# A change to a kernel

A Trainium2 kernel in Tile. Each change is traced through the code before it is run; then its result is given, and at the end why.

## The inputs

From the reference program:

~~~python
D_MODEL = 1024
BATCH = 1
SEQ = 2048
DEPTH = 1
CHUNK = 64
N_LEFT_CHUNKS = 8
HEAD_DIM = 64
D_ATT = 3 * D_MODEL // 8
D_RET = 3 * D_MODEL // 8
D_CONV = D_MODEL - D_ATT - D_RET
D_MIX = D_ATT + D_CONV + D_RET
H_ATT = D_ATT // HEAD_DIM
H_RET = D_RET // HEAD_DIM
CONV_K = 31
REL_CLIP = 128
D_FF = 4 * D_MODEL
D_PLE = 256
ROPE_THETA = 10000.0
EPS = 1e-6
SPLIT_SIZES = [D_ATT, D_ATT, D_ATT, 2 * D_CONV, D_RET, D_RET, D_RET, D_RET]
D_IN = sum(SPLIT_SIZES)
kernel_name = "hymba_style_chunk_causal_hybrid_trunk"
_first_inputs = setup_inputs
_narrow_inputs = setup_inputs
~~~

The reference program's inputs, by name, type and shape:

~~~text
x: float32 [1, 2048, 1024]
p: float32 [1, 1, 2048, 256]
norm_mix_g: float32 [1, 1024]
w_in: float32 [1, 1024, 3200]
qn_g: float32 [1, 64]
kn_g: float32 [1, 64]
rel_bias: float32 [1, 6, 257]
conv_w: float32 [1, 31, 256]
conv_b: float32 [1, 256]
conv_ln_g: float32 [1, 256]
conv_ln_b: float32 [1, 256]
conv_pw_w: float32 [1, 256, 256]
conv_pw_b: float32 [1, 256]
ret_gn_g: float32 [1, 384]
w_o: float32 [1, 1024, 1024]
norm_ffn_g: float32 [1, 1024]
w1: float32 [1, 1024, 4096]
w2: float32 [1, 4096, 1024]
norm_ple_g: float32 [1, 1024]
w_pg: float32 [1, 1024, 1024]
w_ple: float32 [1, 256, 1024]
~~~

## The kernel

This version passes the check below. Parts that the changes do not touch are left out, as marked.

~~~python
import math
from contextlib import ExitStack
import numpy as np
import concourse.bass as bass
import concourse.tile as tile
from concourse import mybir
from concourse.masks import make_identity
from concourse._compat import with_exitstack
F32 = mybir.dt.float32
F32R = mybir.dt.float32r
AF = mybir.ActivationFunctionType
ALU = mybir.AluOpType
AX = mybir.AxisListType
P = 128
D = 1024
S = 2048
T = 512
NB = S // T
NT = T // P
KT = D // P
HD = 64
NH = 6
NPAIR = NH // 2
NTAP = 31
DC = 256
DFF = 4096
EPS = 1e-6
UNIT = 1024
HALF = 512
AHEAD = 1500
LATE = -2000
AT, RT = (2, 4, 6), (3, 5, 7)
@with_exitstack
def trunk(ctx, tc, a, out):
    nc = tc.nc
    V, A, G, PE = nc.vector, nc.scalar, nc.gpsimd, nc.tensor
    cpool = ctx.enter_context(tc.tile_pool(name="const", bufs=1))
    sp = ctx.enter_context(tc.tile_pool(name="sp", bufs=1))
    ps = ctx.enter_context(tc.tile_pool(name="ps", bufs=1, space=bass.MemoryType.PSUM))
    def ctile(name, shape, src=None, dt=F32):
        t = cpool.tile(shape, dt, tag=name, name=name)
        if src is not None:
            nc.sync.dma_start(t, src)
        return t
    def stile(tag, bufs, shape, name=None, dt=F32):
        return sp.tile(list(shape), dt, tag=tag, name=name or tag, bufs=bufs)
    def rawt(name):
        return stile("raw", 2, [P, UNIT], name)
    def whalf(name):
        return stile("w", 9, [P, 2, HALF], name, F32R)
    def big(name, slot):
        return stile(f"big{slot}", 1, [P, 8, T], name, F32R)
    def anat(name):
        return stile("anat", 4, [P, 512], name)
    def rnat(name):
        return stile("rnat", 4, [P, 512], name)
    def etmp(name):
        return stile("et", 4, [P, 256], name)
    def tmp(name, n):
        return stile("t", 4, [P, n], name)
    def kv(name, shape=(P, 512), dt=F32):
        return stile("kv", 17, shape, name, dt)
    def cv(name, dt=F32, n=T):
        return stile("cv", 5, [P, n], name, dt)
    def accb():
        return ps.tile([P, 512], F32, tag="acc", name="acc", bufs=2)
    def sb2(name):
        return ps.tile([P, 1024], F32, tag="s", name=name, bufs=2)
    def rbank(name):
        return ps.tile([P, 512], F32, tag="r", name=name, bufs=1)
    def pob(name):
        return ps.tile([P, NT, P], F32, tag="po", name=name, bufs=1)
    def f(t):
        return t.bitcast(F32)
# ... lines 75 to 77 left out
        with tc.high_priority(offset=AHEAD):
# ... lines 79 to 89 left out
    def wnat(srcs, n=HALF):
        ws = [w for s in srcs for w in wunit(s, n)]
        return lambda k: (ws[k][:, 0, :n], ws[k][:, 1, :n])
    def wstat(src):
        ws = wunit(src)
        return lambda k: tuple(ws[k // 4][:, i, (k % 4) * P : (k % 4) * P + P] for i in range(2))
    def mm3(o, x, y, start, stop):
        PE.matmul(o, x[0], y[0], start=start, stop=False)
        PE.matmul(o, x[0], y[1], start=False, stop=False)
        PE.matmul(o, x[1], y[0], start=False, stop=stop)
    def cost(n):
        return 3 * n / 2400.0
    def mm3s(o, x, y, start, stop):
        c = cost(o.shape[-1]) / 3
        PE.matmul(o, x[0], y[0], start=start, stop=False)
        yield c
        PE.matmul(o, x[0], y[1], start=False, stop=False)
        yield c
        PE.matmul(o, x[1], y[0], start=False, stop=stop)
    def gemm(items, nk, lag, lhs, rhs, n, evac):
        items = list(items)
        banks = {}
        for step in range((len(items) - 1) * lag + nk):
            for i, it in enumerate(items):
                k = step - i * lag
                if 0 <= k < nk:
                    if k == 0:
                        banks[i] = accb()
                    yield from mm3s(banks[i][:, :n], lhs(it, k), rhs(it, k), k == 0, k == nk - 1)
                    if k == nk - 1:
                        evac(it, banks.pop(i))
                    yield cost(n) / 3
    def tok(xh, xl, k0=0):
        return lambda t, k: (xh[:, k0 + k, t * P : t * P + P], xl[:, k0 + k, t * P : t * P + P])
    def stationary(w, nk, hi, lo, o):
        for k in range(nk):
            mm3(o, w(k), (hi(k), lo(k)), k == 0, k == nk - 1)
    def rstd(o, var, n):
        G.tensor_tensor(o, var, nhalf[:, :n], ALU.pow)
    def split_tr(b, hi, lo, scale):
        A.activation(hi, b, AF.Copy, scale=scale)
        V.scalar_tensor_tensor(lo, b, scale, f(hi), ALU.mult, ALU.subtract)
    def stat_steps(w, nk, hi, lo, o, n):
        for k in range(nk):
            yield from mm3s(o, w(k), (hi(k), lo(k)), k == 0, k == nk - 1)
            yield cost(n) / 3
    def sumsq(halves, junk, ss, t):
        for j in range(2):
            A.activation(junk[j], halves[j], AF.Square, scale=1.0 / 32.0, accum_out=ss[:, 2 * t + j : 2 * t + j + 1])
    def meansq(ss, c=0, n=NT):
        v = ss[:, : 2 * NT].rearrange("p (t j) -> p t j", j=2)[:, c : c + n]
        o = ss[:, 2 * NT + c : 2 * NT + c + n]
        V.scalar_tensor_tensor(o, v[:, :, 1], EPS, v[:, :, 0], ALU.add, ALU.add)
        return o
    def norm_tr(h, gidx, c, j, hi, lo):
        b = sb2("ntr")
        x = slice(c * 256, c * 256 + 256)
        for k in range(4):
            for i in range(2):
                PE.transpose(b[:, k * 256 + i * P : k * 256 + i * P + P], h[2 * c + i][j][:, k * P : k * P + P], ident)
        for k in range(4):
            g = ng[:, gidx, 4 * j + k : 4 * j + k + 1]
            split_tr(b[:, k * 256 : k * 256 + 256], hi[:, 4 * j + k, x], lo[:, 4 * j + k, x], g)
    def hstats(h, ss, t):
        junk = [tmp("junk", 512) for _ in range(2)]
        A.activation(junk[0], h[t][0], AF.Square, scale=1.0 / 32.0, accum_out=ss[:, 2 * t : 2 * t + 1])
        V.tensor_tensor_reduce(junk[1], h[t][1], h[t][1], 1.0 / D, 0.0, ALU.mult, ALU.add, ss[:, 2 * t + 1 : 2 * t + 2])
    cur = {}
    NFH = 3
    def xnorm(blk):
        xh, xl = big("xh", 0), big("xl", 1)
        cur["x"] = xh, xl
        tk = slice(blk * T, blk * T + T)
        ss = stile("xss", 1, [P, 40])
        def stats(t):
            x = [(anat if blk else rnat)("xs") for _ in range(2)]
            with tc.high_priority(offset=AHEAD):
                for j in range(2):
                    nc.sync.dma_start(x[j], a["x"][blk * T + t * P : blk * T + t * P + P, j * 512 : j * 512 + 512])
            sumsq(x, x, ss, t)
        for k in range(KT):
            raw = anat("xraw")
            with tc.high_priority(offset=AHEAD):
                nc.sync.dma_start(raw, a["xT"][k][:, tk])
            split_tr(raw, xh[:, k], xl[:, k], ng[:, 0, k : k + 1])
            yield
        for t in range(NT):
            stats(t)
            yield
        r = ss[:, 12:16]
        rstd(r, meansq(ss), NT)
        rk = ss[:, 16:40].rearrange("p (t n) -> p t n", n=NH)
        V.tensor_tensor(rk, kdec.unsqueeze(1).to_broadcast([P, NT, NH]),
                        r.unsqueeze(2).to_broadcast([P, NT, NH]), ALU.mult)
        cur["r"], cur["rk"] = r, rk
        yield
    def rbcast():
        b = rbank("rb")
        for t in range(NT):
            dg = stile("rk", 1, [P, P], "dg")
            V.tensor_scalar(dg, ident, cur["r"][:, t : t + 1], None, ALU.mult)
            PE.matmul(b[:, t * P : t * P + P], ones, dg, start=True, stop=True)
        R = cv("R")
        A.activation(R, b[:, :T], AF.Copy)
        return R
    def conv_proj(blk):
        xh, xl = cur["x"]
        hi, lo = (lambda k: xh[:, k]), (lambda k: xl[:, k])
        gls = []
        for c in range(2):
            if blk == 0:
                s = sb2("cvp")
            bank = lambda i: accb() if blk else s[:, i * 512 : i * 512 + 512]
            b = bank(0)
            w = lambda i: cur["w"][2 * c + i] if blk == 0 else wstat(a["wc"][2 * c + i])
            yield from stat_steps(w(0), KT, hi, lo, b, T)
            if c == 0:
                R = rbcast()
            sig = tmp("sig", T)
            V.tensor_tensor(sig, b, R, ALU.mult)
            A.activation(sig, sig, AF.Sigmoid)
            G.tensor_tensor(sig, sig, R, ALU.mult)
            gl = cv("gl", n=T + NTAP - 1)
            V.tensor_copy(gl[:, : NTAP - 1], hist[:, c])
            b = bank(1)
            yield from stat_steps(w(1), KT, hi, lo, b, T)
            V.tensor_tensor(gl[:, NTAP - 1 :], b, sig, ALU.mult)
            V.tensor_copy(hist[:, c], gl[:, T:])
            gls.append(gl)
        ys = []
        with tc.high_priority(offset=LATE):
            for c in range(2):
                gl = gls[c]
                y = cv("y")
                V.tensor_scalar(y, gl[:, :T], cw[:, c, 0:1], cvec[:, 0, c : c + 1], ALU.mult, ALU.add)
                for j in range(1, NTAP):
                    V.scalar_tensor_tensor(y, gl[:, j : j + T], cw[:, c, j : j + 1], y, ALU.mult, ALU.add)
                ys.append(y)
        cur["ys"] = ys
    def conv_mix():
        ys = cur["ys"]
        mh, ml = mix()
        b = sb2("cvt")
        b4 = b.rearrange("p (t n) -> p t n", n=DC)
        s6 = stile("s6", 1, [P, 40])
        for t in range(NT):
            for c in range(2):
                PE.transpose(b4[:, t, c * P : c * P + P], ys[c][:, t * P : t * P + P], ident)
            V.bn_stats(s6[:, 6 * t : 6 * t + 6], b4[:, t])
            V.bn_aggr(s6[:, 24 + 2 * t : 26 + 2 * t], s6[:, 6 * t : 6 * t + 6])
            if t % 2:
                yield
        mv = s6[:, 24:32].rearrange("p (t c) -> p t c", c=2)
        V.tensor_scalar(s6[:, 32:36], mv[:, :, 1], EPS, None, ALU.add)
        rstd(s6[:, 36:40], s6[:, 32:36], 4)
        z = [cv("z") for _ in range(2)]
        for t in range(NT):
            V.tensor_scalar(z[t // 2][:, (t % 2) * DC : (t % 2) * DC + DC], b4[:, t], s6[:, 24 + 2 * t : 25 + 2 * t],
                            s6[:, 36 + t : 37 + t], ALU.subtract, ALU.mult)
        yield
        pw = wnat([a["pw"]], DC)
        b2 = sb2("cvb")
        for t in range(NT):
            for c in range(2):
                PE.transpose(b2[:, c * 512 + t * P : c * 512 + t * P + P],
                             z[t // 2][:, (t % 2) * DC + c * P : (t % 2) * DC + c * P + P], ident)
            if t % 2:
                yield
        hl = []
        for c in range(2):
            A.activation(ys[c], b2[:, c * 512 : c * 512 + 512], AF.Silu,
                         bias=cvec[:, 2, c : c + 1], scale=cvec[:, 1, c : c + 1])
        for c in range(2):
            yh, yl = cv("yh", F32R), cv("yl", F32R)
            A.activation(yh, ys[c], AF.Copy)
            V.tensor_tensor(yl, ys[c], f(yh), ALU.subtract)
            hl.append((yh, yl))
        yield
        s = sb2("cpw")
        for c in range(2):
            b = s[:, c * 512 : c * 512 + 512]
            w = lambda k: tuple(x[:, c * P : c * P + P] for x in pw(k))
            for k in range(2):
                mm3(b, w(k), hl[k], k == 0, k == 1)
                yield
            bias = cvec[:, 3, c : c + 1]
            A.activation(mh[:, c], b, AF.Identity, bias=bias)
            V.scalar_tensor_tensor(ml[:, c], b, bias, f(mh[:, c]), ALU.add, ALU.subtract)
    def att_proj(p):
        xh, xl = cur["x"]
        r = cur["r"]
        nats = [None] * NT
        v = kv("v", (P, NT, P))
        cur["an", p], cur["v", p] = nats, v
        def evac(t, b):
            n = anat("an")
            raw, sq = etmp("qk"), etmp("sq")
            rt = r[:, t : t + 1]
            A.activation(raw, b[:, :256], AF.Copy, scale=rt)
            A.activation(v[:, t], b[:, 256:384], AF.Copy, scale=rt)
            A.activation(sq, raw, AF.Square)
            ss = stile("ass", 4, [P, 12])
            V.tensor_reduce(ss[:, 0:4], sq.rearrange("p (g d) -> p g d", d=HD), AX.X, ALU.add)
            V.tensor_scalar(ss[:, 4:8], ss[:, 0:4], 1.0 / HD, EPS, ALU.mult, ALU.add)
            rstd(ss[:, 8:12], ss[:, 4:8], 4)
            G.tensor_tensor(n.rearrange("p (g r d) -> p g r d", r=2, d=HD),
                            raw.rearrange("p (g d) -> p g d", d=HD).unsqueeze(2).to_broadcast([P, 4, 2, HD]),
                            ss[:, 8:12].unsqueeze(2).unsqueeze(3).to_broadcast([P, 4, 2, HD]), ALU.mult)
            nats[t] = n
        rhs = wnat(a["wa"][p], 384)
        yield from gemm(range(NT), KT, 4, tok(xh, xl), lambda t, k: rhs(k), 384, evac)
    def mix():
        if "m" not in cur:
            cur["m"] = big("mh", 2), big("ml", 3)
        return cur["m"]
    def att_mix(p):
        nats, v = cur["an", p], cur["v", p]
        kprev, vprev = kvc[p]
        q, k = [], []
        for j, gain in enumerate((qg, kg)):
            trb = sb2("qkT")
            for h in range(2):
                for t in range(NT):
                    PE.transpose(trb[:, h * 512 + t * P : h * 512 + t * P + P],
                                 nats[t][:, (2 * j + h) * P : (2 * j + h + 1) * P], ident)
                b = trb[:, h * 512 : h * 512 + 512]
                if j == 0:
                    qh, ql = kv("qh", dt=F32R), kv("ql", dt=F32R)
                    split_tr(b, qh, ql, gain[:, 0:1])
                    q.append((qh, ql))
                else:
                    kk = kv("k", dt=F32R)
                    A.activation(kk, b, AF.Copy, scale=gain[:, 0:1])
                    V.scalar_tensor_tensor(kk[HD:], b[HD:], gain[HD:, 0:1], f(kk)[HD:], ALU.mult, ALU.subtract)
                    k.append(kk)
                yield
        rs = stile("rs", 2, [P, 16])
        bias = []
        for h in range(2):
            bt = stile("bias", 2, [P, 640])
            with tc.high_priority(offset=200):
                nc.sync.dma_start(bt, a["bias"][2 * p + h])
            bias.append(bt)
        po = pob("po")
        def scores(t, h):
            x = slice(t * P, t * P + P)
            s = sb2("sc")
            c0 = t * P if kprev is not None else 512
            c1 = 512 + (t + 1) * P
            segs = [(k[h], 0, 512, c1 - 512)]
            if kprev is not None:
                segs.append((kprev[h], c0, c0, 512 - c0))
            for kk, ko, so, n in segs:
                for j in range(2):
                    PE.matmul(s[:, so : so + n], q[h][j][:, x], kk[:, ko : ko + n], start=(j == 0), stop=(j == 1))
            n = c1 - c0
            pt = tmp("pt", 640)
            nm = stile("nm", 3, [P, 1])
            V.tensor_tensor_reduce(pt[:, :n], s[:, c0:c1], bias[h][:, 640 - n :], -1.0, 3e38,
                                   ALU.add, ALU.min, nm[:, 0:1])
            A.activation(pt[:, :n], pt[:, :n], AF.Exp, bias=nm[:, 0:1], scale=-1.0,
                         accum_out=rs[:, 2 * t + h : 2 * t + h + 1])
            return s, pt, c0 // P, n // P
        def trans(t, h, s, pt, g0, nch):
            n = nch * P
            for c in range(nch):
                PE.transpose(s[:, c * P : c * P + P], pt[:, c * P : c * P + P], ident)
            pT = tmp("pT", 640)
            if h == 0:
                A.activation(pT[:, :n], s[:, :n], AF.Copy)
            else:
                V.tensor_copy(pT[:, :n], s[:, :n])
            return pT
        def values(t, h, pT, g0, nch):
            hr = slice(h * HD, h * HD + HD)
            for c in range(nch):
                g = g0 + c
                vv = vprev[:, g] if g < 4 else v[:, g - 4]
                PE.matmul(po[:, t, hr], pT[:, c * P : c * P + P], vv[:, hr], start=(c == 0), stop=(c == nch - 1))
                yield VW
        th = [(t, h) for t in range(NT) for h in range(2)]
        sc, pv = {}, None
        for i in range(2):
            sc[i] = scores(*th[i])
            yield
        for i in range(8):
            pT = trans(*th[i], *sc[i])
            yield TW
            if i < 6:
                sc[i + 2] = scores(*th[i + 2])
                yield VW
            if pv:
                yield from values(*pv)
            pv = (*th[i], pT, *sc.pop(i)[2:])
        yield from values(*pv)
        kvc[p] = k, v
        mh, ml = mix()
        o = tmp("o", 512).rearrange("p (t n) -> p t n", n=P)
        V.reciprocal(rs[:, 8:16], rs[:, 0:8])
        V.tensor_tensor(o.rearrange("p t (h d) -> p (t h) d", d=HD), po.rearrange("p t (h d) -> p (t h) d", d=HD),
                        rs[:, 8:16].unsqueeze(2).to_broadcast([P, 8, HD]), ALU.mult)
        yield
        b = sb2("oT")
        for t in range(NT):
            PE.transpose(b[:, t * P : t * P + P], o[:, t], ident)
        A.activation(mh[:, AT[p]], b[:, :T], AF.Copy)
        V.tensor_tensor(ml[:, AT[p]], b[:, :T], f(mh[:, AT[p]]), ALU.subtract)
        yield
    def ret_proj(blk, p):
        xh, xl = cur["x"]
        r, rk = cur["r"], cur["rk"]
        if p == 0:
            cs = cur["cs"] = stile("cs", 1, [P, NT, 96])
            with tc.high_priority(offset=200):
                nc.sync.dma_start(cs, a["rope"][blk])
        cs = cur["cs"]
        nats = [None] * NT
        cur["rn", p] = nats
        def evac(t, b):
            n = rnat("rn")
            raw, rb = etmp("rqk"), etmp("rb")
            rt = r[:, t : t + 1]
            A.activation(raw, b[:, :256], AF.Copy, scale=rt)
            for h in range(2):
                x = slice(256 + h * HD, 256 + h * HD + HD)
                A.activation(n[:, x], b[:, x], AF.Copy, scale=rk[:, t, 2 * p + h : 2 * p + h + 1])
            A.activation(n[:, 384:], b[:, 384:], AF.Copy, scale=rt)
            bc = lambda x, m: x.unsqueeze(1).to_broadcast([P, m, 32])
            r4 = raw.rearrange("p (g s d) -> p g s d", s=2, d=32)
            b4 = rb.rearrange("p (g s d) -> p g s d", s=2, d=32)
            V.tensor_tensor(b4[:, :, 0], r4[:, :, 1], bc(cs[:, t, 32:64], 4), ALU.mult)
            V.tensor_tensor(b4[:, :, 1], r4[:, :, 0], bc(cs[:, t, 64:], 4), ALU.mult)
            V.tensor_tensor(n[:, :256].rearrange("p (g d) -> p g d", d=32), raw.rearrange("p (g d) -> p g d", d=32),
                            bc(cs[:, t, :32], 8), ALU.mult)
            G.tensor_tensor(n[:, :256], n[:, :256], rb, ALU.add)
            nats[t] = n
        rhs = wnat(a["wr"][p])
        yield from gemm(range(NT), KT, 4, tok(xh, xl), lambda t, k: rhs(k), 512, evac)
    def ret_mix(p):
        nats = cur["rn", p]
        o = stile("ro", 1, [P, NT, P])
        for t in range(NT):
            A.activation(nats[t][:, 384:], nats[t][:, 384:], AF.Silu)
        for t in range(NT):
            n = nats[t]
            s = rbank("rs")
            for j in range(2):
                PE.transpose(s[:, j * P : j * P + P], n[:, j * P : j * P + P], ident)
            kT = stile("rk", 1, [P, P])
            at = stile("rat", 1, [P, 256])
            qT = stile("rq", 1, [P, P])
            A.activation(kT, s[:, P:256], AF.Copy)
            for h in range(2):
                hr = slice(h * HD, h * HD + HD)
                V.tensor_copy(qz[hr, h], s[hr, :P])
            A.activation(qT, s[:, :P], AF.Copy)
            yield 1.6
            PE.matmul(s[:, 256:], kT, qz.rearrange("p h n -> p (h n)"), start=True, stop=True)
            yield VW
            PE.matmul(s[:, P:256], n[:, P : 2 * P], n[:, 256:384], start=True, stop=True)
            V.tensor_tensor(at, s[:, 256:], rmask[:, 2 * p : 2 * p + 2].rearrange("p h n -> p (h n)"), ALU.mult)
            yield 1.4
            PE.matmul(s[:, :P], qT, st[p], start=True, stop=False)
            yield VW
            for h in range(2):
                hr = slice(h * HD, h * HD + HD)
                PE.matmul(s[:, hr], at[:, h * P : h * P + P], n[:, 256 + h * HD : 256 + h * HD + HD],
                          start=False, stop=(h == 1))
                yield VW
            A.activation(o[:, t], s[:, :P], AF.Copy)
            for h in range(2):
                hr = slice(h * HD, h * HD + HD)
                V.scalar_tensor_tensor(st[p][hr, hr], st[p][hr, hr], gstate[hr, p : p + 1],
                                       s[hr, P + h * HD : P + h * HD + HD], ALU.mult, ALU.add)
            g6 = stile("g6", 2, [P, 20])
            for h in range(2):
                V.bn_stats(g6[:, 6 * h : 6 * h + 6], o[:, t, h * HD : h * HD + HD])
                V.bn_aggr(g6[:, 12 + 2 * h : 14 + 2 * h], g6[:, 6 * h : 6 * h + 6])
            gv = g6[:, 12:16].rearrange("p (h c) -> p h c", c=2)[:, :, 1]
            V.tensor_tensor(g6[:, 16:18], gv, geps[:, 2 * p : 2 * p + 2], ALU.add)
            rstd(g6[:, 18:20], g6[:, 16:18], 2)
            for h in range(2):
                hr = slice(h * HD, h * HD + HD)
                V.tensor_scalar(o[:, t, hr], o[:, t, hr], g6[:, 12 + 2 * h : 13 + 2 * h], None, ALU.subtract)
            o3 = o[:, t].rearrange("p (h d) -> p h d", d=HD)
            G.tensor_tensor(o3, o3, g6[:, 18:20].unsqueeze(2).to_broadcast([P, 2, HD]), ALU.mult)
            G.tensor_tensor(o[:, t], o[:, t], n[:, 384:], ALU.mult)
            yield
        yield 3
        mh, ml = mix()
        b = rbank("roT")
        for t in range(NT):
            PE.transpose(b[:, t * P : t * P + P], o[:, t], ident)
        split_tr(b, mh[:, RT[p]], ml[:, RT[p]], gng[:, p : p + 1])
        yield
    def wo_a(blk):
        mh, ml = mix()
        h = [[None, None] for _ in range(NT)]
        cur["h"] = h
        def evac(it, b):
            t, half = it
            V.tensor_tensor(h[t][half], h[t][half], b, ALU.add)
        for half in range(2):
            rhs = wnat([a["w_o"][half][u] for u in range(3)])
            with tc.high_priority(offset=AHEAD):
                for t in range(NT):
                    h[t][half] = kv("h")
                    nc.sync.dma_start(h[t][half], a["x"][blk * T + t * P : blk * T + t * P + P, half * 512 : half * 512 + 512])
            yield from gemm([(t, half) for t in range(NT)], 6, 3, lambda it, k: tok(mh, ml)(it[0], k),
                            lambda it, k: rhs(k), 512, evac)
    def wo_b():
        mh, ml = mix()
        h = cur["h"]
        def evac(it, b):
            t, half = it
            V.tensor_tensor(h[t][half], h[t][half], b, ALU.add)
        rhs = [wnat([a["w_o"][half][3]]) for half in range(2)]
        yield from gemm([(t, half) for t in range(NT) for half in range(2)], 2, 1,
                        lambda it, k: tok(mh, ml, 6)(it[0], k), lambda it, k: rhs[it[1]](k), 512, evac)
        del cur["m"]
    def norm2():
        h = cur["h"]
        xh, xl = big("xh", 0), big("xl", 1)
        cur["x2"] = xh, xl
        for c in range(2):
            for j in range(2):
                norm_tr(h, 1, c, j, xh, xl)
                yield
    def norm2_stats():
        ss = stile("nss", 1, [P, 16])
        cur["r2"] = ss[:, 12:16]
        for t in range(NT):
            hstats(cur["h"], ss, t)
            yield
        V.reciprocal(ss[:, 12:16], meansq(ss))
        yield
    def ffn_act(hid, j, b, x):
        r = tmp("r", T)
        s = tmp("sqr", T)
        A.activation(r[:, x], b, AF.Relu)
        G.tensor_tensor(s[:, x], r[:, x], r[:, x], ALU.mult)
        A.activation(hid[:, j, x], r[:, x], AF.Square)
        V.tensor_tensor(hid[:, 4 + j, x], s[:, x], f(hid[:, j, x]), ALU.subtract)
# ... lines 533 to 556 left out
        def evac(it, b):
            t, half = it
            V.scalar_tensor_tensor(h[t][half], b, cur["r2"][:, t : t + 1], h[t][half], ALU.mult, ALU.add)
# ... lines 560 to 568 left out
    def late(slots):
        h = cur["h"]
        xh, xl = big("xh", slots[0]), big("xl", slots[1])
        cur["x3"] = xh, xl
        ss = stile("nss", 1, [P, 16])
        for c in range(2):
            for j in range(2):
                norm_tr(h, 2, c, j, xh, xl)
                yield
        for t in range(NT):
            hstats(h, ss, t)
            yield
        rstd(ss[:, 12:16], meansq(ss), NT)
        cur["r3"] = ss[:, 12:16]
        yield
    def gate(blk, half):
        xh, xl = cur["x3"]
        h = cur["h"]
        b0 = blk * T
        if half == 0:
            pt = []
            with tc.high_priority(offset=AHEAD):
                for k in range(2):
                    raw = tmp("praw", T)
                    nc.sync.dma_start(raw, a["pT"][k][:, b0 : b0 + T])
                    ph, pl = f(anat("ph")).bitcast(F32R), f(anat("pl")).bitcast(F32R)
                    A.activation(ph, raw, AF.Copy)
                    G.tensor_tensor(pl, raw, f(ph), ALU.subtract)
                    pt.append((ph, pl))
            cur["pt"] = pt
        pt = cur["pt"]
        w = wnat([a["w_ple"][half]])
        emb = []
        for t in range(NT):
            if t % 2 == 0:
                s = sb2("ple")
            o = s[:, (t % 2) * 512 : (t % 2) * 512 + 512]
            x = slice(t * P, t * P + P)
            for k in range(2):
                yield from mm3s(o, (pt[k][0][:, x], pt[k][1][:, x]), w(k), k == 0, k == 1)
                yield cost(512) / 3
            emb.append(o)
        sl = slice(half * 512, half * 512 + 512)
        def evac(t, b):
            gt = tmp("gate", 512)
            A.activation(gt, b, AF.Sigmoid, scale=cur["r3"][:, t : t + 1])
            V.tensor_tensor(gt, gt, emb[t], ALU.mult)
            G.tensor_tensor(h[t][half], h[t][half], gt, ALU.add)
            nc.sync.dma_start(out[b0 + t * P : b0 + t * P + P, sl], h[t][half])
        rhs = wnat(a["w_pg"][half])
        yield from gemm(range(NT), KT, 4, tok(xh, xl), lambda t, k: rhs(k), 512, evac)
    VW, TW = 0.27, 0.65
    WA = 6 + 8 * (TW + 6 * VW) + 2
    WR = 4 * (4 + 4 * VW) + 4
    kvc = [(None, None)] * NPAIR
    ng_ = DFF // 512
    segs, start = [], {}
    total = [0.0]
    def seg(name, gen, c):
        start[name] = (total[0], c)
        segs.append(gen)
        total[0] += c
    cP, cA = 32 * cost(512), 32 * cost(384)
    for b in range(NB):
# ... lines 633 to 636 left out
        for p in range(NPAIR):
            seg(("ap", b, p), lambda p=p: att_proj(p), cA)
            seg(("rp", b, p), lambda b=b, p=p: ret_proj(b, p), cP)
        seg(("woa", b), lambda b=b: wo_a(b), 48 * cost(512))
        seg(("wob", b), wo_b, 16 * cost(512))
        seg(("g1", b, 0), lambda: ffn1(0), cP)
        for g in range(ng_):
            if g + 1 < ng_:
                seg(("g1", b, g + 1), lambda g=g: ffn1(g + 1), cP)
            seg(("g2", b, g), lambda b=b, g=g: ffn2(g, g == ng_ - 1 and b == NB - 1), cP)
    for half in range(2):
        seg(("gate", NB - 1, half), lambda half=half: gate(NB - 1, half), cP + 8 * cost(512))
    tasks = []
    def at(name, frac):
        s, c = start[name]
        return s + frac * c
    def flow(gen, w, t0, t1):
        place(gen, [t0, t1 - t0], w)
    def spread(n, t0, t1):
        return [t0 + (t1 - t0) * i / (n - 1) for i in range(n)]
    def place(gen, ts, w=None):
        tasks.append([ts[0], ts[1:], len(tasks), gen, None, w])
    L = NB - 1
    for b in range(NB):
        if b:
            place(lambda b=b: xnorm(b), spread(13, at(("g2", b - 1, 6), 0.05), at(("g2", b - 1, 7), 0.8)))
            place(lambda: late((2, 3)), spread(9, at(("conv", b), 0.02), at(("conv", b), 0.95)))
        for p in range(NPAIR):
            e = at(("ap", b, p + 1), 0.3) if p < 2 else at(("woa", b), 0.12)
            flow(lambda p=p: att_mix(p), WA, at(("rp", b, p), 0.2), e)
            if p < 2:
                flow(lambda p=p: ret_mix(p), WR, at(("ap", b, p + 1), 0.1), at(("rp", b, p + 1), 0.4))
            else:
                flow(lambda p=p: ret_mix(p), WR, at(("woa", b), 0.1), at(("woa", b), 0.9))
        place(conv_mix, spread(10, at(("ap", b, 1), 0.35), at(("rp", b, 1), 0.15)))
        place(norm2, [at(("wob", b), 0.7), at(("wob", b), 0.82), at(("g1", b, 0), 0.005), at(("g1", b, 0), 0.05)])
        place(norm2_stats, spread(5, at(("g1", b, 0), 0.6), at(("g1", b, 1), 0.7)))
    place(lambda: late((0, 1)), [at(("g2", L, 7), x) for x in (0.6, 0.75)]
          + spread(7, at(("gate", L, 0), 0.005), at(("gate", L, 0), 0.12)))
    def run_tasks(pos):
        while True:
            due = [t for t in tasks if t[0] <= pos]
            if not due:
                return
            t = min(due, key=lambda t: (t[0], t[2]))
            if t[4] is None:
                t[4] = t[3]()
            try:
                c = next(t[4])
                if t[5]:
                    t[0] += (c or 1.0) * t[1][0] / t[5]
                else:
                    t[0] = t[1].pop(0) if t[1] else t[0]
            except StopIteration:
                tasks.remove(t)
    with tc.high_priority(offset=AHEAD):
        ng = ctile("ng", [P, 3, KT], a["norm_g"])
        ident = ctile("ident", [P, P])
        make_identity(nc, ident)
        ones = ctile("ones", [P, P])
        G.memset(ones, 1.0)
        nhalf = ctile("nhalf", [P, 4])
        G.memset(nhalf, -0.5)
        kdec = ctile("kdec", [P, NH], a["kdec"])
    cur["w"] = [wstat(a["wc"][0])]
    first = xnorm(0)
    for k in range(KT):
        next(first)
        if k == 3:
            cur["w"].append(wstat(a["wc"][1]))
    cur["w"] += [wstat(a["wc"][i]) for i in (2, 3)]
    for _ in first:
# ... lines 709 to 713 left out
    cvec = ctile("cvec", [P, 4, 2], a["cvec"])
# ... lines 715 to 721 left out
    G.memset(qz, 0.0)
    st = []
    for p in range(NPAIR):
        st.append(ctile(f"st{p}", [P, P]))
        G.memset(st[p], 0.0)
    pos = 0.0
    for gen in segs:
        for c in gen():
            pos += c
            run_tasks(pos)
    run_tasks(1e9)
def _consts():
    pos = np.arange(S, dtype=np.float32)
    inv = np.float32(10000.0) ** (-np.arange(0, HD, 2, dtype=np.float32) / np.float32(HD))
    ang = pos[:, None] * inv[None, :]
    cs = np.concatenate([np.cos(ang), -np.sin(ang), np.sin(ang)], axis=1).astype(np.float32)
    rope = cs.reshape(NB, NT, P, 96).transpose(0, 2, 1, 3)
    g = 1.0 - 2.0 ** (-5.0 - np.arange(NH, dtype=np.float64))
    lg = np.log(g)
    n = np.arange(P)
    k_, q_ = n[:, None], n[None, :]
    same = (k_ // 64) == (q_ // 64)
    dist = np.where(same, np.abs(q_ - k_), q_ - k_)
    keep = same | (q_ > k_)
    ex = dist - (q_ + 1) - (127 - k_)
    mask = np.where(keep[:, None, :], np.exp(lg[None, :, None] * ex[:, None, :]), 0.0)
    qd = np.exp(lg[None, :] * (n[:, None] + 1)) / 8.0
    kd = np.exp(lg[None, :] * (127 - n[:, None]))
    gst = np.repeat(np.exp(lg * P).reshape(NPAIR, 2).T, HD, axis=0)
    c = lambda x: np.ascontiguousarray(x, dtype=np.float32)
    return dict(rope=c(rope), rmask=c(mask), kdec=c(kd), geps=c(EPS / (qd * qd)), gstate=c(gst))
def _layout(i):
# ... lines 754 to 760 left out
    def units(cols, nu):
        n = cols.shape[1]
        nk = cols.shape[0] // (nu * P)
        return cols.reshape(nu, nk, P, n).transpose(0, 2, 1, 3).reshape(nu, P, nk * n)
    def pair(offs, p):
        return np.concatenate([win[:, f + p * P : f + p * P + P] for f in offs], axis=1)
# ... lines 767 to 783 left out
    o["qn_g"] = c(np.tile(i["qn_g"][0], 2)[:, None])
    o["kn_g"] = c(np.tile(i["kn_g"][0], 2)[:, None])
# ... lines 786 to 790 left out
def kernel(**inputs):
# ... lines 792 to 795 left out
    for name, arr in _layout({k: np.asarray(v) for k, v in inputs.items()}).items():
        arr = np.ascontiguousarray(arr)
        arrays[f"in_{name}_dram"] = arr
        aps[name] = nc.dram_tensor(f"in_{name}_dram", arr.shape, mybir.dt.from_np(arr.dtype), kind="ExternalInput").ap()
    o = nc.dram_tensor("out_0_dram", (S, D), F32, kind="ExternalOutput").ap()
# ... lines 801 to 805 left out
~~~

## The check

Each version is built for the chip and then run in the instruction-level simulator with its race detector on. The run must end, and the outputs must be finite and agree with the reference within bounds. A version can fail by a data race, a semaphore race, a deadlock, NaN or inf, wrong values, a read of memory that it has not written, or a refusal by the build. The simulator fills memory that was never written with NaN and refuses most reads of bytes that still belong to an earlier tile. Tile gives a tile its slot at its first write; tiles of one tag take their slots in the order in which the code first writes them, while other ready work may be reordered; a deadlock over slots is found when the kernel is built. The race detector takes semaphore waits and drains, with what follows from them, as order. Queue order serves between TensorE's matmuls and transposes, except in the row-tile case below; on another engine it does not order a compute instruction's write after an earlier compute instruction's read, whatever the distance. It also counts as data races, when nothing orders them, two engines on one PSUM bank and 32-partition quadrant, reads included; two matmuls from different row tiles of one tiling mode into one bank and quadrant; and two Pool instructions in which different Q7 cores both read or both write the same 16 partitions, the cores being counted from each operand's start partition. A wait on an engine's compute instruction covers its earlier compute instructions. Most reads of SBUF or PSUM bytes last written under another tensor's name are refused, padding included.

## Change 1, to the kernel above

~~~diff
--- before.py
+++ after.py
@@ -33,7 +33,18 @@
 @with_exitstack
 def trunk(ctx, tc, a, out):
     nc = tc.nc
-    V, A, G, PE = nc.vector, nc.scalar, nc.gpsimd, nc.tensor
+    V, A, G = nc.vector, nc.scalar, nc.gpsimd
+    clk = [0.0]
+    class PE:
+        @staticmethod
+        def matmul(o, x, y, start, stop):
+            n = y.shape[-1]
+            clk[0] += max(n, 256) / 2400.0 if y.dtype == F32R else max(4 * n, 512) / 2400.0
+            tc.keep_in_program_order(nc.tensor.matmul(o, x, y, start=start, stop=stop))
+        @staticmethod
+        def transpose(o, x, i):
+            clk[0] += 256 / 2400.0
+            tc.keep_in_program_order(nc.tensor.transpose(o, x, i))
     cpool = ctx.enter_context(tc.tile_pool(name="const", bufs=1))
     sp = ctx.enter_context(tc.tile_pool(name="sp", bufs=1))
     ps = ctx.enter_context(tc.tile_pool(name="ps", bufs=1, space=bass.MemoryType.PSUM))
@@ -155,6 +166,7 @@
         A.activation(junk[0], h[t][0], AF.Square, scale=1.0 / 32.0, accum_out=ss[:, 2 * t : 2 * t + 1])
         V.tensor_tensor_reduce(junk[1], h[t][1], h[t][1], 1.0 / D, 0.0, ALU.mult, ALU.add, ss[:, 2 * t + 1 : 2 * t + 2])
     cur = {}
+    W = dict(qk=0.5, qs=1.5, st=2.6, ss=0.3, ts=1.3, vo=1.2, oo=1.2, r1=1.6, r2=1.2, r3=1.0, r4=3.0, c1=3.0, c2=1.0, c3=0.6)
     NFH = 3
     def xnorm(blk):
         xh, xl = big("xh", 0), big("xl", 1)
@@ -196,26 +208,36 @@
         xh, xl = cur["x"]
         hi, lo = (lambda k: xh[:, k]), (lambda k: xl[:, k])
         gls = []
-        for c in range(2):
-            if blk == 0:
-                s = sb2("cvp")
-            bank = lambda i: accb() if blk else s[:, i * 512 : i * 512 + 512]
-            b = bank(0)
-            w = lambda i: cur["w"][2 * c + i] if blk == 0 else wstat(a["wc"][2 * c + i])
-            yield from stat_steps(w(0), KT, hi, lo, b, T)
-            if c == 0:
-                R = rbcast()
+        def sigmoid(b):
             sig = tmp("sig", T)
-            V.tensor_tensor(sig, b, R, ALU.mult)
+            V.tensor_tensor(sig, b, cur["R"], ALU.mult)
             A.activation(sig, sig, AF.Sigmoid)
-            G.tensor_tensor(sig, sig, R, ALU.mult)
+            G.tensor_tensor(sig, sig, cur["R"], ALU.mult)
+            return sig
+        def glu(c, b, sig):
             gl = cv("gl", n=T + NTAP - 1)
             V.tensor_copy(gl[:, : NTAP - 1], hist[:, c])
-            b = bank(1)
-            yield from stat_steps(w(1), KT, hi, lo, b, T)
             V.tensor_tensor(gl[:, NTAP - 1 :], b, sig, ALU.mult)
             V.tensor_copy(hist[:, c], gl[:, T:])
             gls.append(gl)
+        if blk == 0:
+            ss = [sb2("cvp") for _ in range(2)]
+            bs = [s[:, i * 512 : i * 512 + 512] for s in ss for i in range(2)]
+            for i in range(4):
+                yield from stat_steps(cur["w"][i], KT, hi, lo, bs[i], T)
+            cur["R"] = rbcast()
+            for c in range(2):
+                glu(c, bs[2 * c + 1], sigmoid(bs[2 * c]))
+        else:
+            for c in range(2):
+                b = accb()
+                yield from stat_steps(wstat(a["wc"][2 * c]), KT, hi, lo, b, T)
+                if c == 0:
+                    cur["R"] = rbcast()
+                sig = sigmoid(b)
+                b = accb()
+                yield from stat_steps(wstat(a["wc"][2 * c + 1]), KT, hi, lo, b, T)
+                glu(c, b, sig)
         ys = []
         with tc.high_priority(offset=LATE):
             for c in range(2):
@@ -229,52 +251,48 @@
     def conv_mix():
         ys = cur["ys"]
         mh, ml = mix()
-        b = sb2("cvt")
-        b4 = b.rearrange("p (t n) -> p t n", n=DC)
-        s6 = stile("s6", 1, [P, 40])
-        for t in range(NT):
-            for c in range(2):
-                PE.transpose(b4[:, t, c * P : c * P + P], ys[c][:, t * P : t * P + P], ident)
-            V.bn_stats(s6[:, 6 * t : 6 * t + 6], b4[:, t])
-            V.bn_aggr(s6[:, 24 + 2 * t : 26 + 2 * t], s6[:, 6 * t : 6 * t + 6])
-            if t % 2:
-                yield
-        mv = s6[:, 24:32].rearrange("p (t c) -> p t c", c=2)
-        V.tensor_scalar(s6[:, 32:36], mv[:, :, 1], EPS, None, ALU.add)
-        rstd(s6[:, 36:40], s6[:, 32:36], 4)
         z = [cv("z") for _ in range(2)]
-        for t in range(NT):
-            V.tensor_scalar(z[t // 2][:, (t % 2) * DC : (t % 2) * DC + DC], b4[:, t], s6[:, 24 + 2 * t : 25 + 2 * t],
-                            s6[:, 36 + t : 37 + t], ALU.subtract, ALU.mult)
-        yield
+        for u in range(2):
+            b = rbank("cvt")
+            b2 = b.rearrange("p (t n) -> p t n", n=DC)
+            s6 = stile("s6", 2, [P, 20])
+            for i in range(2):
+                t = 2 * u + i
+                for c in range(2):
+                    PE.transpose(b2[:, i, c * P : c * P + P], ys[c][:, t * P : t * P + P], ident)
+                V.bn_stats(s6[:, 6 * i : 6 * i + 6], b2[:, i])
+                V.bn_aggr(s6[:, 12 + 2 * i : 14 + 2 * i], s6[:, 6 * i : 6 * i + 6])
+            mv = s6[:, 12:16].rearrange("p (t c) -> p t c", c=2)
+            V.tensor_scalar(s6[:, 16:18], mv[:, :, 1], EPS, None, ALU.add)
+            rstd(s6[:, 18:20], s6[:, 16:18], 2)
+            for i in range(2):
+                V.tensor_scalar(z[u][:, i * DC : i * DC + DC], b2[:, i], s6[:, 12 + 2 * i : 13 + 2 * i],
+                                s6[:, 18 + i : 19 + i], ALU.subtract, ALU.mult)
+            yield W["c1"]
         pw = wnat([a["pw"]], DC)
-        b2 = sb2("cvb")
-        for t in range(NT):
-            for c in range(2):
-                PE.transpose(b2[:, c * 512 + t * P : c * 512 + t * P + P],
-                             z[t // 2][:, (t % 2) * DC + c * P : (t % 2) * DC + c * P + P], ident)
-            if t % 2:
-                yield
         hl = []
         for c in range(2):
-            A.activation(ys[c], b2[:, c * 512 : c * 512 + 512], AF.Silu,
-                         bias=cvec[:, 2, c : c + 1], scale=cvec[:, 1, c : c + 1])
-        for c in range(2):
+            b = rbank("cvb")
+            for t in range(NT):
+                PE.transpose(b[:, t * P : t * P + P], z[t // 2][:, (t % 2) * DC + c * P : (t % 2) * DC + c * P + P], ident)
+            A.activation(ys[c], b, AF.Silu, bias=cvec[:, 2, c : c + 1], scale=cvec[:, 1, c : c + 1])
             yh, yl = cv("yh", F32R), cv("yl", F32R)
             A.activation(yh, ys[c], AF.Copy)
             V.tensor_tensor(yl, ys[c], f(yh), ALU.subtract)
             hl.append((yh, yl))
-        yield
-        s = sb2("cpw")
+            yield W["c2"]
+        yield W["c3"]
         for c in range(2):
-            b = s[:, c * 512 : c * 512 + 512]
+            b = rbank("cpw")
             w = lambda k: tuple(x[:, c * P : c * P + P] for x in pw(k))
             for k in range(2):
-                mm3(b, w(k), hl[k], k == 0, k == 1)
-                yield
+                for _ in mm3s(b, w(k), hl[k], k == 0, k == 1):
+                    yield 0
+                yield 0
             bias = cvec[:, 3, c : c + 1]
             A.activation(mh[:, c], b, AF.Identity, bias=bias)
             V.scalar_tensor_tensor(ml[:, c], b, bias, f(mh[:, c]), ALU.add, ALU.subtract)
+            yield W["c2"]
     def att_proj(p):
         xh, xl = cur["x"]
         r = cur["r"]
@@ -307,12 +325,10 @@
         kprev, vprev = kvc[p]
         q, k = [], []
         for j, gain in enumerate((qg, kg)):
-            trb = sb2("qkT")
             for h in range(2):
+                b = sb2("qkT")[:, :T]
                 for t in range(NT):
-                    PE.transpose(trb[:, h * 512 + t * P : h * 512 + t * P + P],
-                                 nats[t][:, (2 * j + h) * P : (2 * j + h + 1) * P], ident)
-                b = trb[:, h * 512 : h * 512 + 512]
+                    PE.transpose(b[:, t * P : t * P + P], nats[t][:, (2 * j + h) * P : (2 * j + h + 1) * P], ident)
                 if j == 0:
                     qh, ql = kv("qh", dt=F32R), kv("ql", dt=F32R)
                     split_tr(b, qh, ql, gain[:, 0:1])
@@ -322,7 +338,8 @@
                     A.activation(kk, b, AF.Copy, scale=gain[:, 0:1])
                     V.scalar_tensor_tensor(kk[HD:], b[HD:], gain[HD:, 0:1], f(kk)[HD:], ALU.mult, ALU.subtract)
                     k.append(kk)
-                yield
+                yield W["qk"]
+        yield W["qs"]
         rs = stile("rs", 2, [P, 16])
         bias = []
         for h in range(2):
@@ -366,35 +383,41 @@
                 g = g0 + c
                 vv = vprev[:, g] if g < 4 else v[:, g - 4]
                 PE.matmul(po[:, t, hr], pT[:, c * P : c * P + P], vv[:, hr], start=(c == 0), stop=(c == nch - 1))
-                yield VW
+                yield 0
         th = [(t, h) for t in range(NT) for h in range(2)]
-        sc, pv = {}, None
+        sc, rdy, pv = {}, {}, None
         for i in range(2):
             sc[i] = scores(*th[i])
-            yield
+            rdy[i] = clk[0] + W["st"]
+            yield W["ss"]
         for i in range(8):
+            yield rdy[i] - clk[0]
             pT = trans(*th[i], *sc[i])
-            yield TW
-            if i < 6:
-                sc[i + 2] = scores(*th[i + 2])
-                yield VW
+            done = clk[0] + W["ts"]
+            yield 0
             if pv:
                 yield from values(*pv)
             pv = (*th[i], pT, *sc.pop(i)[2:])
+            yield done - clk[0]
+            if i < 6:
+                sc[i + 2] = scores(*th[i + 2])
+                rdy[i + 2] = clk[0] + W["st"]
+                yield 0
         yield from values(*pv)
+        yield W["vo"]
         kvc[p] = k, v
         mh, ml = mix()
         o = tmp("o", 512).rearrange("p (t n) -> p t n", n=P)
         V.reciprocal(rs[:, 8:16], rs[:, 0:8])
         V.tensor_tensor(o.rearrange("p t (h d) -> p (t h) d", d=HD), po.rearrange("p t (h d) -> p (t h) d", d=HD),
                         rs[:, 8:16].unsqueeze(2).to_broadcast([P, 8, HD]), ALU.mult)
-        yield
+        yield W["oo"]
         b = sb2("oT")
         for t in range(NT):
             PE.transpose(b[:, t * P : t * P + P], o[:, t], ident)
         A.activation(mh[:, AT[p]], b[:, :T], AF.Copy)
         V.tensor_tensor(ml[:, AT[p]], b[:, :T], f(mh[:, AT[p]]), ALU.subtract)
-        yield
+        yield 0
     def ret_proj(blk, p):
         xh, xl = cur["x"]
         r, rk = cur["r"], cur["rk"]
@@ -443,19 +466,19 @@
                 hr = slice(h * HD, h * HD + HD)
                 V.tensor_copy(qz[hr, h], s[hr, :P])
             A.activation(qT, s[:, :P], AF.Copy)
-            yield 1.6
+            yield W["r1"]
             PE.matmul(s[:, 256:], kT, qz.rearrange("p h n -> p (h n)"), start=True, stop=True)
-            yield VW
+            yield 0
             PE.matmul(s[:, P:256], n[:, P : 2 * P], n[:, 256:384], start=True, stop=True)
             V.tensor_tensor(at, s[:, 256:], rmask[:, 2 * p : 2 * p + 2].rearrange("p h n -> p (h n)"), ALU.mult)
-            yield 1.4
+            yield W["r2"]
             PE.matmul(s[:, :P], qT, st[p], start=True, stop=False)
-            yield VW
+            yield 0
             for h in range(2):
                 hr = slice(h * HD, h * HD + HD)
                 PE.matmul(s[:, hr], at[:, h * P : h * P + P], n[:, 256 + h * HD : 256 + h * HD + HD],
                           start=False, stop=(h == 1))
-                yield VW
+                yield 0
             A.activation(o[:, t], s[:, :P], AF.Copy)
             for h in range(2):
                 hr = slice(h * HD, h * HD + HD)
@@ -474,14 +497,14 @@
             o3 = o[:, t].rearrange("p (h d) -> p h d", d=HD)
             G.tensor_tensor(o3, o3, g6[:, 18:20].unsqueeze(2).to_broadcast([P, 2, HD]), ALU.mult)
             G.tensor_tensor(o[:, t], o[:, t], n[:, 384:], ALU.mult)
-            yield
-        yield 3
+            yield W["r3"]
+        yield W["r4"]
         mh, ml = mix()
         b = rbank("roT")
         for t in range(NT):
             PE.transpose(b[:, t * P : t * P + P], o[:, t], ident)
         split_tr(b, mh[:, RT[p]], ml[:, RT[p]], gng[:, p : p + 1])
-        yield
+        yield 0
     def wo_a(blk):
         mh, ml = mix()
         h = [[None, None] for _ in range(NT)]
@@ -514,7 +537,7 @@
         for c in range(2):
             for j in range(2):
                 norm_tr(h, 1, c, j, xh, xl)
-                yield
+                yield 0
     def norm2_stats():
         ss = stile("nss", 1, [P, 16])
         cur["r2"] = ss[:, 12:16]
@@ -617,9 +640,6 @@
             nc.sync.dma_start(out[b0 + t * P : b0 + t * P + P, sl], h[t][half])
         rhs = wnat(a["w_pg"][half])
         yield from gemm(range(NT), KT, 4, tok(xh, xl), lambda t, k: rhs(k), 512, evac)
-    VW, TW = 0.27, 0.65
-    WA = 6 + 8 * (TW + 6 * VW) + 2
-    WR = 4 * (4 + 4 * VW) + 4
     kvc = [(None, None)] * NPAIR
     ng_ = DFF // 512
     segs, start = [], {}
@@ -647,48 +667,55 @@
     for half in range(2):
         seg(("gate", NB - 1, half), lambda half=half: gate(NB - 1, half), cP + 8 * cost(512))
     tasks = []
+    AS, RS, CS, CE, RE = 0.25, 0.1, 0.3, 0.3, 0.6
     def at(name, frac):
         s, c = start[name]
         return s + frac * c
-    def flow(gen, w, t0, t1):
-        place(gen, [t0, t1 - t0], w)
     def spread(n, t0, t1):
         return [t0 + (t1 - t0) * i / (n - 1) for i in range(n)]
-    def place(gen, ts, w=None):
-        tasks.append([ts[0], ts[1:], len(tasks), gen, None, w])
+    def place(gen, ts):
+        tasks.append([ts, gen, None])
+    chains = [[], []]
+    def chain(i, gen, start, end):
+        chains[i].append([start, end, gen, None, 0.0])
     L = NB - 1
     for b in range(NB):
         if b:
             place(lambda b=b: xnorm(b), spread(13, at(("g2", b - 1, 6), 0.05), at(("g2", b - 1, 7), 0.8)))
             place(lambda: late((2, 3)), spread(9, at(("conv", b), 0.02), at(("conv", b), 0.95)))
+        cw_at = ("ap", b, 0) if b else ("rp", b, 0)
+        chain(1, conv_mix, at(cw_at, CS), at(("ap", b, 1), CE))
         for p in range(NPAIR):
-            e = at(("ap", b, p + 1), 0.3) if p < 2 else at(("woa", b), 0.12)
-            flow(lambda p=p: att_mix(p), WA, at(("rp", b, p), 0.2), e)
-            if p < 2:
-                flow(lambda p=p: ret_mix(p), WR, at(("ap", b, p + 1), 0.1), at(("rp", b, p + 1), 0.4))
-            else:
-                flow(lambda p=p: ret_mix(p), WR, at(("woa", b), 0.1), at(("woa", b), 0.9))
-        place(conv_mix, spread(10, at(("ap", b, 1), 0.35), at(("rp", b, 1), 0.15)))
+            nxt = ("rp", b, p + 1) if p < 2 else ("wob", b)
+            chain(0, lambda p=p: att_mix(p), at(("rp", b, p), AS), at(nxt, 0.0))
+            chain(1, lambda p=p: ret_mix(p), at(("ap", b, p + 1), RS) if p < 2 else at(("woa", b), RS / 2),
+                  at(nxt, RE if p < 2 else 0.0))
         place(norm2, [at(("wob", b), 0.7), at(("wob", b), 0.82), at(("g1", b, 0), 0.005), at(("g1", b, 0), 0.05)])
         place(norm2_stats, spread(5, at(("g1", b, 0), 0.6), at(("g1", b, 1), 0.7)))
     place(lambda: late((0, 1)), [at(("g2", L, 7), x) for x in (0.6, 0.75)]
           + spread(7, at(("gate", L, 0), 0.005), at(("gate", L, 0), 0.12)))
-    def run_tasks(pos):
-        while True:
-            due = [t for t in tasks if t[0] <= pos]
-            if not due:
-                return
-            t = min(due, key=lambda t: (t[0], t[2]))
-            if t[4] is None:
-                t[4] = t[3]()
-            try:
-                c = next(t[4])
-                if t[5]:
-                    t[0] += (c or 1.0) * t[1][0] / t[5]
-                else:
-                    t[0] = t[1].pop(0) if t[1] else t[0]
-            except StopIteration:
+    def advance(pos):
+        for t in list(tasks):
+            while t[0] and t[0][0] <= pos:
+                t[0].pop(0)
+                if t[2] is None:
+                    t[2] = t[1]()
+                next(t[2], None)
+            if not t[0]:
+                for _ in t[2]:
+                    pass
                 tasks.remove(t)
+        for c in chains:
+            while c and c[0][0] <= pos:
+                t = c[0]
+                if t[1] > pos and clk[0] < t[4]:
+                    break
+                if t[3] is None:
+                    t[3] = t[2]()
+                try:
+                    t[4] = clk[0] + next(t[3]) + 0.01
+                except StopIteration:
+                    c.pop(0)
     with tc.high_priority(offset=AHEAD):
         ng = ctile("ng", [P, 3, KT], a["norm_g"])
         ident = ctile("ident", [P, P])
@@ -728,8 +755,8 @@
     for gen in segs:
         for c in gen():
             pos += c
-            run_tasks(pos)
-    run_tasks(1e9)
+            advance(pos)
+    advance(1e9)
 def _consts():
     pos = np.arange(S, dtype=np.float32)
     inv = np.float32(10000.0) ** (-np.arange(0, HD, 2, dtype=np.float32) / np.float32(HD))
~~~

### Trace

1. Hunks in order.
   - `PE` becomes a class. Every matmul and transpose goes through `tc.keep_in_program_order`, and `clk` counts PE time.
   - `W` holds wait lengths.
   - `conv_proj`: block 0 takes two "s" tiles (4 banks), runs four products, then `rbcast`, then both `glu`s. Later blocks keep the old shape.
   - `conv_mix`: moves from "s" to "r" (bufs 1). `s6` becomes two [P,20] tiles, `z` is obtained first, and "cvb" and "cpw" are taken once per c.
   - `att_mix`: one "s" tile per head for qkT. `scores(i+2)` now follows `values`.
   - `ret_mix`, `norm2`: only yields change.
   - Scheduler: placed tasks plus two chains. `conv_mix` moves to ("rp",0,0)+0.3 in block 0 and ("ap",b,0)+0.3 later.

2. Block 0 `conv_proj`. `bs` has four halves of two "s" tiles. `cur["w"]` has four entries, two w tiles each, so 8 of 9 slots. `cur["r"]` is set by the drained `xnorm(0)`. `R` is written by `rbcast` before `sigmoid` reads it. No chain runs before rp 0, so both "s" slots are free for this. Closed by `cur["R"] = rbcast()`.

3. `s6` columns: bn_stats 0..11, bn_aggr 12..15, variance plus EPS 16..17, rstd 18..19. Readers use 12+2i, 13+2i and 18+i, which matches. `nhalf[:, :2]` exists. The views `b2[:, i]` are 256 wide in a 512-wide bank. In bounds.

4. Tag "cv", 5 slots: R, gl, gl, y, y, then z, z, yh, yl, yh, yl. z0, z1 and yh0 take the slots of R, gl0 and gl1. Does yl0 hang? The live tiles are y0, y1, z0, z1, yh0. The z tiles go free at the c=1 transposes, later in PE order. Those need only "r", which `A.activation(ys[c], b, AF.Silu...)` frees, and no PE instruction in between needs yl0. Afterwards yl1 takes y0's slot. No cycle here.

5. Tag "kv", 17 slots, later blocks. There are 9 kept tiles, 7 of `att_mix(p)` (v, four q, two k) and the next v, which makes 17. In `wo_a` eight `h` come on top, four per half, so `att_mix(2)` must have issued its last scores and values before the last of them can take its slot. It starts at rp 2 + 0.25, with 15.36 units of position before `woa`. Steps with PE work followed by `yield 0` run back to back, since `clk` already passes `t[4]`, so it consumes roughly 12 units. It is done before `woa`.

6. Tag "rnat": evac t=0 of `ret_proj(p+1)` comes at pair 12 of 32 and needs tile 0 of `ret_mix(p)` released. The chain starts at ap(p+1)+0.1 with about 5 units per t. It is released before the rp segment. `wo_b` reads row 6 before its first `advance`, and rounding could miss the forced end, but both mixes finish naturally before that.

7. Tag "w", bufs 9, is the remaining shared tag inside a chain: `pw = wnat([a["pw"]], DC)`. `wunit` is partly left out, but `ws[k][:, 0, :n], ws[k][:, 1, :n]` is indexed by k, and `whalf` is [P,2,HALF], hi and lo. So `rhs` in `ret_proj(0, 0)` holds eight tiles (k = 0..7), and `pw` asks for two more. 8 + 2 = 10 > 9. pw0 takes the ninth slot. pw1 needs `ws[0]` released.

8. When is `ws[0]` last read? In `gemm(range(NT), KT, 4, ...)` item i is active in steps 4i..4i+7, and item 3 reads k=0 at step 12. Pairs before step 12: 4 (steps 0-3) + 8 (4-7) + 8 (8-11) = 20. Step 12 does item 2 and then item 3, so the last reader is pair 22. A pair costs 0.64, so pair 21 ends at 13.44 units into rp 0 and pair 22 ends at 14.08.

9. When does the chain emit the cpw product for block 0? It starts at 0.3 · 20.48 = 6.14.
   - `t[4] = clk[0] + next(t[3]) + 0.01` reads `clk` before the step, so the step's own PE time counts towards the wait.
   - u=0: 4 transposes are 0.43, leaving 2.58 of 3.01, which is 13 advances of 0.2133 = 2.77. u=1 is the same, for a sum of 5.55.
   - cvb c=0 and c=1: 1.01 − 0.43 = 0.58, 3 advances = 0.64 each, for 1.28.
   - `yield W["c3"]`: 0.61, 3 advances = 0.64.
   - Sum: 6.14 + 7.47 = about 13.6 with chain 0 idle, with under one grid step for the start rounding.

   Chain 0 is not idle. `att_mix(0)` starts at 0.25 · 20.48 = 5.12, and its transposes, scores, and values (up to 0.85 for four chunks) all add to `clk` without adding to `pos`. About 1.5 of the 7.47 units vanish, so cpw is emitted before 13.44.

10. Does the product stop between k=0 and k=1? Each matmul there adds 512/2400 = 0.213 to `clk`, more than the 0.01 margin, so the `while` goes on and k=1 follows at once. The PE order is therefore: pairs up to roughly 15-20 of `ret_proj`, cpw k=0, cpw k=1 (reads pw1), and later pair 22 (last read of `ws[0]`).

11. Follow that order. cpw k=1 waits for pw1 to be written. pw1's first write waits for a "w" slot. Tiles of the tag are first written in code order, and the eight `rhs` tiles come before pw, so they hold eight slots and pw0 the ninth. The first to go free is `ws[0]`, after pair 22. `tc.keep_in_program_order` puts pair 22 behind cpw k=1. This is a cycle. Before the change PE instructions had no such edge, so the gemm could go ahead of cpw. No other engine can break it, as the last reads of those tiles are PE's.

12. Later blocks: the start is 4.6 into ap 0, where pair 22 ends at 10.56. Without other PE work cpw comes near 12, after the release, so the fault lies in block 0.

13. Races and values elsewhere: all new accesses are to tiles with tracked dependencies, and the "r" bank is used by chain 1 and `rbcast` in sequence. The Trainium skill, PSUM page, says a group's first matmul clears the bank's bits. Each cpw group now has its own bank tile and starts with k == 0, so it is sound.

14. Weighing: the only fault found is the slot cycle on "w" in block 0. It rests on one w tile per k, which the printed indexing shows. It is met while the kernel is built, before any value exists. The forecast is a deadlock over slots.

Verdict before the run: it deadlocks (chance of passing: 14 in 100).

### Result

The version deadlocked.

~~~text
DeadlockException: Deadlock detected!
Tile bias_1412 (needed by I-1413, InstDMACopy from kernel.py::348) is waiting for a slot of tag 'bias' (without tag= or offset=, a tile's tag is its name) of pool 'sp' (bufs=2); all of that tag's slots are held by bias_703, bias_705.
Tile cs_6323 (needed by I-6324, InstDMACopy from kernel.py::427) is waiting for a slot of tag 'cs' (without tag= or offset=, a tile's tag is its name) of pool 'sp' (bufs=1); all of that tag's slots are held by cs_568.
Tile raw_995 (needed by I-996, InstDMACopy from kernel.py::91) is waiting for a slot of tag 'raw' (without tag= or offset=, a tile's tag is its name) of pool 'sp' (bufs=2); all of that tag's slots are held by raw_768, raw_987.
Tile w_773 (needed by I-774, InstActivation from kernel.py::95) is waiting for a slot of tag 'w' (without tag= or offset=, a tile's tag is its name) of pool 'sp' (bufs=9); all of that tag's slots are held by w_572, w_575, w_580, w_583, w_588, w_591, w_596, w_599, w_770.
If the tiles on a line above must be live at the same time, raise bufs= for their tag or give some of them another tag.
  line 828, in kernel: with tile.TileContext(nc) as tc:
~~~

## Trying a fix

Steps 7 to 11 found it: `w_773` is pw1, `w_770` is pw0, and the eight from `w_572` to `w_599` are the `rhs` of `ret_proj(0, 0)`. The bias, cs and raw lines follow. Block 0's `conv_mix` must start after pair 22.

~~~diff
--- before.py
+++ after.py
@@ -685,5 +685,5 @@
             place(lambda: late((2, 3)), spread(9, at(("conv", b), 0.02), at(("conv", b), 0.95)))
         cw_at = ("ap", b, 0) if b else ("rp", b, 0)
-        chain(1, conv_mix, at(cw_at, CS), at(("ap", b, 1), CE))
+        chain(1, conv_mix, at(cw_at, CS if b else 0.7), at(("ap", b, 1), CE))
         for p in range(NPAIR):
             nxt = ("rp", b, p + 1) if p < 2 else ("wob", b)
~~~

Block 0's chain now starts at 14.34, after pair 22 at 14.08, so pw1 can take the slot of `ws[0]`. New risk: pw must precede the eight tiles of ap 1. It comes by about 20.05, before 20.48, and the forced end at 4.61 into ap 1 releases pw before pair 11 needs the eighth tile, at 4.80. Margins are narrow but computed; no slot is added. A hidden second cycle remains possible. Chance of passing: 77 in 100.

The patched version passed the check.

The run confirms that starting block 0's `conv_mix` at 0.7 of its segment removes the slot cycle, and the check finds no second fault behind it; the patched version was not run on a chip. The patch cures the order. The sentence "Block 0's `conv_mix` must start after pair 22" asks too much: only cpw k=1, the first PE instruction that reads pw1, must stand after pair 22, and the earlier steps of `conv_mix` may stand before it. The patch gives up part of block 0's earlier start: 0.7 of ("rp", 0, 0) is still before the ("ap", 0, 1) + 0.35 of the kernel above, while later blocks keep `CS`. Their cpw still clears pair 22 by timing alone, about 12 against 10.56, so another retiming there would need the same check.

## Why change 1 failed

A matmul that waits for a slot must not stand, in a fixed PE order, ahead of the matmul that frees that slot. The order comes from `tc.keep_in_program_order` in the code. The earlier kernel had the same pool and `pw` lines, but no such call on PE instructions, and it started block 0's `conv_mix` later, at ("ap", 0, 1) + 0.35.

The trace in hindsight. The forecast was right, and steps 7 to 11 decided it.

Step 6 is false in "evac t=0 of `ret_proj(p+1)` comes at pair 12 of 32". Steps 0 to 3 give 4 pairs and steps 4 to 6 give 6, and item 0 goes first in step 7, so it is pair 11. The conclusion of that step does not change.

Step 7 is false in calling "w" the remaining shared tag inside a chain: `att_mix` also takes tiles of "s" and "t", which placed tasks and segments share and which no step counts. Its count for "w" holds. Step 7 rested on the partly omitted `wunit`; the message settles one tile per k. Step 5's "roughly 12 units" and the "15-20" in step 10 were estimates; neither the message nor the patched version's pass gives them.

To carry over. When one engine's program order is pinned and a change pins it or moves a task within it, count the live tiles of each shared tag. For any tile over the limit, check that its first consumer on that engine comes, in that order, after the engine's last read of the tile whose slot it needs.
